# A change to a kernel

A Trainium2 kernel in raw Bass. Each change is traced through the code before it is run; then its result is given, and at the end why.

## The inputs

From the reference program:

~~~python
D_MODEL = 1024
BATCH = 1
SEQ = 512
DEPTH = 1
CHUNK = 64
EPS = 1e-6
ATTN_HEADS = 16
ATTN_KV_HEADS = 4
HEAD_DIM = 64
WINDOW = 128
WINDOW_CHUNKS = WINDOW // CHUNK
ROPE_THETA = 10000.0
Q_W = ATTN_HEADS * HEAD_DIM
KV_W = ATTN_KV_HEADS * HEAD_DIM
SSD_INNER = 2 * D_MODEL
SSD_HEAD_DIM = 64
SSD_HEADS = SSD_INNER // SSD_HEAD_DIM
SSD_GROUPS = 4
SSD_HPG = SSD_HEADS // SSD_GROUPS
SSD_STATE = 128
SSD_CONV = 4
BC_W = SSD_GROUPS * SSD_STATE
SSD_CONV_DIM = SSD_INNER + 2 * BC_W
D_FF = 2816
FFN_CONV = 3
IN_WIDTHS = (Q_W, KV_W, KV_W, SSD_INNER, SSD_CONV_DIM, SSD_HEADS, D_MODEL, D_MODEL)
D_IN = sum(IN_WIDTHS)
kernel_name = "hybrid_swa_sink_ssd_convffn_block"
_drawn_inputs = setup_inputs
def setup_inputs(seed: int = 0) -> dict:
    key = jax.random.key(seed)
    ks = jax.random.split(key, 24)
    nrm = lambda k, shape, scale: jax.random.normal(k, shape, jnp.float32) * scale
    gain = lambda k, n: 1.0 + nrm(k, (DEPTH, n), 0.05)
    dt0 = jnp.exp(jax.random.uniform(ks[6], (DEPTH, SSD_HEADS), jnp.float32,
                                     math.log(1e-3), math.log(1e-1)))
    offsets = jax.random.randint(ks[1], (BATCH, 1), 0, 4096, dtype=jnp.int32)
    return {
        "x": nrm(ks[0], (BATCH, SEQ, D_MODEL), 1.0),
        "positions": offsets + jnp.arange(SEQ, dtype=jnp.int32)[None, :],
        "mix_pre_norm": gain(ks[2], D_MODEL),
        "w_in": nrm(ks[3], (DEPTH, D_MODEL, D_IN), D_MODEL ** -0.5),
        "attn_sinks": nrm(ks[4], (DEPTH, ATTN_HEADS), 0.5),
        "ssd_conv_w": nrm(ks[5], (DEPTH, SSD_CONV, SSD_CONV_DIM), SSD_CONV ** -0.5),
        "ssd_conv_b": nrm(ks[7], (DEPTH, SSD_CONV_DIM), 0.02),
        "ssd_dt_bias": dt0 + jnp.log(-jnp.expm1(-dt0)),
        "ssd_a_log": jnp.log(jax.random.uniform(ks[8], (DEPTH, SSD_HEADS), jnp.float32, 1.0, 16.0)),
        "ssd_d": 1.0 + nrm(ks[9], (DEPTH, SSD_HEADS), 0.05),
        "ssd_norm": gain(ks[10], SSD_INNER),
        "w_attn_out": nrm(ks[11], (DEPTH, Q_W, D_MODEL), Q_W ** -0.5),
        "w_ssd_out": nrm(ks[12], (DEPTH, SSD_INNER, D_MODEL), SSD_INNER ** -0.5),
        "w_out": nrm(ks[13], (DEPTH, D_MODEL, D_MODEL), D_MODEL ** -0.5),
        "mix_post_norm": gain(ks[14], D_MODEL),
        "ffn_pre_norm": gain(ks[15], D_MODEL),
        "w_up": nrm(ks[16], (DEPTH, D_MODEL, 2 * D_FF), D_MODEL ** -0.5),
        "ffn_conv_w": nrm(ks[17], (DEPTH, FFN_CONV, 2 * D_FF), FFN_CONV ** -0.5),
        "ffn_conv_b": nrm(ks[18], (DEPTH, 2 * D_FF), 0.02),
        "w_down": nrm(ks[19], (DEPTH, D_FF, D_MODEL), D_FF ** -0.5),
        "ffn_post_norm": gain(ks[20], D_MODEL),
    }
def setup_inputs(seed=0):
    import zlib
    import numpy as np
    out = dict(_drawn_inputs(seed))
    spreads = {}
    factors = {'attn_sinks': 8.0, 'ffn_conv_b': 3.464}
    for name, (base, spread) in spreads.items():
        noise = np.random.default_rng([zlib.crc32(name.encode()), seed]).standard_normal(out[name].shape)
        drawn = base * np.exp(spread * noise) if base else spread * noise
        out[name] = __import__('jax').numpy.asarray(drawn.astype(out[name].dtype))
    for name, factor in factors.items():
        out[name] = (out[name] * factor).astype(out[name].dtype)
    return out
~~~

## The kernel

This version passes the check below. Parts that the changes do not touch are left out, as marked.

~~~python
from contextlib import ExitStack
import concourse.bass as bass
from concourse import mybir
F32 = mybir.dt.float32
F32R = mybir.dt.float32r
I32 = mybir.dt.int32
ALU = mybir.AluOpType
ACT = mybir.ActivationFunctionType
AX_X = mybir.AxisListType.X
P = 128
EPS = 1e-6
ROPE_THETA = 10000.0
# ... lines 13 to 16 left out
def hybrid_block(nc, x, positions, mix_pre_norm, w_in, attn_sinks, ssd_conv_w, ssd_conv_b, ssd_dt_bias,
                 ssd_a_log, ssd_d, ssd_norm, w_attn_out, w_ssd_out, w_out, mix_post_norm,
                 ffn_pre_norm, w_up, ffn_conv_w, ffn_conv_b, w_down, ffn_post_norm, out):
    S, D = x.shape[1], x.shape[2]
    NT, KD = S // P, D // P
    NG = 4
    HD, QH = 64, 4
    SH = 8
    QW, KW = QH * HD, HD
    XW = SH * HD
    BLK = 2048
# ... lines 28 to 59 left out
    with ctx:
        def sb(name, shape, dt=F32, where=ctx):
            return where.enter_context(nc.sbuf_tensor(name, shape, dt))
# ... lines 63 to 73 left out
        small = sb("small", [P, 64])
# ... lines 75 to 94 left out
        conv = sb("conv", [P, 6, S], where=gctx)
# ... lines 96 to 103 left out
        zg = sb("zg", [P, 4, S], where=gctx)
        ones = sb("ones", [P, P], where=gctx)
# ... lines 106 to 109 left out
        state = sb("state", [P, XW], where=gctx)
        xdtd = sb("xdtd", [P, XW], where=gctx)
        sm = sb("sm", [P, 4, QH], where=gctx)
        cb_m = qkv_sb[:, :, 0:P]
        swapped = qkv_sb[:, :, :].rearrange("p t c -> p (t c)")[:, 0:3 * S].rearrange("p (f n) -> p f n", f=3)
# ... lines 115 to 121 left out
        nrow = early[0:KD, 3 * P:4 * P]
        posi = early[0:NT, 4 * P:5 * P].bitcast(I32)
        inv = early[:, 5 * P:5 * P + HALF]
# ... lines 125 to 130 stand in the diff
        gt = sb("gt", [P, 2, S])
        tga = [gt[:, m, :] for m in range(2)]
        resid = xin
# ... lines 134 to 138 left out
        ps = ctx.enter_context(nc.psum_tensor("ps", [P, 8, 512], F32))
        S_ = {}
        for name in (
            "x_in0", "x_in1", "x_in2", "x_in3", "consts_in", "par_in", "par2_in", "posT_ok", "pool_c", "loaded0", "loaded1", "hi_done", "lo_done", "blk_done",
            "band_zero", "dve_chain", "pool_chain", "xsq", "rstd", "xn", "x3_ok", "xT_a", "xT_b", "plain_a", "plain_b", "uhi_a", "uhi_b", "u_ok", "u2_ok", "first_in", "first_hi", "first_lo", "parT_mm", "par_ok",
            "ang_ok", "rope_tab", "hp_ok",
            "qkv_mm", "qkv_sb", "roped", "va_ok", "dtabs", "dtexp", "dt_ok", "decay_mm", "decay_ok",
# ... lines 146 to 153 stand in the diff
        ):
            S_[name] = sem(name)
# ... lines 156 to 169 left out
                eng.wait_ge(s["blk_done"], G * PER_G + (3 + f // 2))
        H_TURNED = (1, 3, 4, 5)
# ... lines 172 to 179 stand in the diff
            return G * 4 + f if f < 4 else G + (INNER if f == 4 else INNER + STATE_W) // P
        def group_heads(G):
# ... lines 182 to 209 left out
        def _(sp):
# ... lines 211 to 245 left out
            def spread_sums(g, t):
                sp.wait_ge(s["fell"], 2 * (g * NT + t))
                sp.dma_start(sums_bc[:, :, :].rearrange("p h l -> p (h l)"), sums_of(g, t)[0].partition_broadcast(P)).then_inc(s["sums_in"], 16)
            def spread_growth(g, t):
# ... lines 250 to 264 stand in the diff
                for c, at, width in ((0, 0, QW), (QW, C_K, KW), (QW + KW, C_V, KW), (QKV, C_DT, NH)):
                    sp.dma_start(v[:, k, c:c + width], rows_of(w_in, 2 * r, 2, at, width)).then_inc(landed, 16)
# ... lines 267 to 270 left out
            for j, v in enumerate((ssd_dt_bias, ssd_a_log, ssd_d)):
                sp.dma_start(hp[:, j, :], v[0].partition_broadcast(P)).then_inc(s["consts_in"], 16)
            sp.dma_start(sinks[:, :], attn_sinks[0].partition_broadcast(P)).then_inc(s["consts_in"], 16)
            for g in range(NG):
                n = PER_G * g
                for r in range(2):
                    put(n + 2 + r, [(wide((n + 2 + r) % 2), rows_of(w_in, 0, KD, C_X + g * XW + 256 * r, 256))])
                if g:
                    spread_sums(g, 0)
                    sp.wait_ge(s["off_mm"], g * (NT - 1))
# ... lines 281 to 323 left out
            for b in range(KD // 2):
# ... lines 325 to 328 left out
                if b == KD // 2 - 1:
                    sp.wait_ge(s["mg_lo"], KD - 2)
                    sp.dma_start(normw[:, 0, :], mix_post_norm[0].partition_broadcast(P)).then_inc(s["res_in"], 16)
                    sp.dma_start(normw[:, 1, :], ffn_post_norm[0].partition_broadcast(P)).then_inc(s["res_in"], 16)
# ... lines 333 to 339 left out
            for h in range(2):
                sp.wait_ge(s["e_ok"], NT + h)
                sp.dma_start(out2[S - P:S, 512 * h:512 * h + 512], work[:, 2 * NT - 2 + h, :]).then_inc(s["stored"], 16)
            sp.wait_ge(s["stored"], 16 * (NT + 1))
        @block.gpsimd
        def _(pool):
            chain = [0]
            def link(ins):
                chain[0] += 1
                ins.then_inc(s["pool_chain"], 1)
                pool.wait_ge(s["pool_chain"], chain[0])
# ... lines 351 to 363 left out
            def inverse_root(dst, ssum, scale, done):
                pool.tensor_scalar(dst, ssum, scale, EPS, ALU.mult, ALU.add).then_inc(s["pool_c"], 1)
                count[0] += 1
                pool.wait_ge(s["pool_c"], count[0])
                pool.tensor_tensor(dst, dst, small[:, 0:1], ALU.pow).then_inc(s[done], 1)
            count = [HALF + 3]
            def root_x(t):
                pool.wait_ge(s["xsq"], t + 1)
                inverse_root(small[:, 8 + t:9 + t], small[:, 4 + t:5 + t], 1.0 / D, "rstd")
# ... lines 373 to 387 left out
            link(pool.tensor_tensor(r3(w0[:, 0:NA]), small[:, 12:16].unsqueeze(2).to_broadcast([P, NT, HALF]),
                                    inv[:, :].unsqueeze(1).to_broadcast([P, NT, HALF]), ALU.mult))
            link(pool.tensor_scalar(w1[:, 0:NA], w0[:, 0:NA], 1.0 / 6.283185307179586, MAGIC, ALU.mult, ALU.add))
            link(pool.tensor_scalar(w1[:, 0:NA], w1[:, 0:NA], -MAGIC, None, ALU.add))
            for c in TWO_PI:
                link(pool.tensor_scalar(w1[:, NA:2 * NA], w1[:, 0:NA], -c, None, ALU.mult))
                link(pool.tensor_tensor(w0[:, 0:NA], w0[:, 0:NA], w1[:, NA:2 * NA], ALU.add))
            link(pool.tensor_scalar(w0[:, 0:NA], w0[:, 0:NA], PI, -PI, ALU.min, ALU.max))
            link(pool.tensor_scalar(w1[:, 0:NA], w0[:, 0:NA], 0.0, None, ALU.min))
            link(pool.tensor_scalar(w1[:, NA:2 * NA], w0[:, 0:NA], 0.0, None, ALU.max))
# ... lines 398 to 407 stand in the diff
                    pool.wait_ge(s["root_ok"], G)
                    pool.wait_ge(s["o_mm"], G * NT)
# ... lines 410 to 423 left out
                for t in range(NT - 1):
                    T = G * NT + t
                    pool.wait_ge(s["decay_ok"], 1)
                    pool.wait_ge(s["st_mm"], G * (NT - 1) + t)
                    pool.wait_ge(s["xdt_ok"], T + 1)
                    pool.tensor_tensor(view(xdtd), view(xdt), dec[:, 0, t, group_heads(G)].unsqueeze(2).to_broadcast([P, SH, HD]),
                                       ALU.mult).then_inc(s["xdtd_ok"], 1)
                    pool.wait_ge(s["grow_in"], 16 * (G * (NT - 1) + t + 1))
                    pool.wait_ge(s["silu_ok"], G * 6 + 6)
                    if t:
                        pool.wait_ge(s["scaled"], G * (NT - 2) + t)
                        pool.wait_ge(s["xdt_ok"], T + 2)
                    else:
                        pool.wait_ge(s["y_mm"], T)
# ... lines 438 to 440 left out
                    pool.tensor_tensor(c_dec[:, :, :], grow_bc[:, :, :],
                                       conv[:, 5, (t + 1) * P:(t + 2) * P].unsqueeze(1).to_broadcast([P, SH, P]),
                                       ALU.mult).then_inc(s["grown"], 1)
                pool.wait_ge(s["grown"], (G + 1) * (NT - 1))
                pool.wait_ge(s["p_blocks"], G + 1)
                pool.wait_ge(s["o_mm"], (G + 1) * NT - 1)
                for i, j in P_MOVES[moved_by_act(G):]:
                    to, of = p_move(i, j)
                    pool.tensor_copy(to, of).then_inc(s["p_moved"], 1)
# ... lines 450 to 470 left out
            pool.tensor_tensor(small[:, c:c + 1], small[:, c:c + 1], small[:, 0:1], ALU.pow).then_inc(s["e_rstd"], 1)
        @block.scalar
        def _(act):
            def hi(sl, landed, n_next, width=BLK, into=None):
# ... lines 475 to 477 left out
                act.activation(whi[sl][:, 0:width] if into is None else into, raw[sl][:, 0:width], ACT.Copy).then_inc(s["hi_done"], 1)
            def square_x(t):
                act.wait_ge(x_in[t], 16)
                act.activation(junk[:, t * D:(t + 1) * D], xin[:, t, :], ACT.Square,
                               accum_out=small[:, 4 + t:5 + t]).then_inc(s["xsq"], 1)
            def u_hi(t, half):
                k = slice(4 * half, 4 * half + 4)
                act.wait_ge(s["plain_b" if half else "plain_a"], t + 1)
                act.activation(uhi[:, k, t * P:(t + 1) * P], plain(t)[:, k, :], ACT.Copy).then_inc(s["uhi_b" if half else "uhi_a"], 1)
# ... lines 487 to 489 left out
            act.activation(par[:, 0, NCP:NCP + KD], ps[:, 7, 0:KD], ACT.Copy).then_inc(s["par_ok"], 1)
            act.activation(small[:, 12:16], ps[:, 7, KD:KD + NT], ACT.Copy).then_inc(s["posT_ok"], 1)
            act.wait_ge(s["first_in"], 64)
            act.activation(whi[0][:, 0:2 * QKV0], raw[0][:, 0:2 * QKV0], ACT.Copy).then_inc(s["first_hi"], 1)
            u_hi(0, 0)
            act.wait_ge(loaded[0], 64)
            act.activation(whi[0][:, 2 * QKV0:4 * QKV0], raw[0][:, 2 * QKV0:4 * QKV0], ACT.Copy).then_inc(s["hi_done"], 1)
# ... lines 497 to 502 left out
            act.activation(xin[:, 3, :], xin[:, 3, :], ACT.Copy, scale=small[:, 11:12]).then_inc(s["x3_ok"], 1)
# ... lines 504 to 509 left out
            act.activation(par[:, 0, 0:NCP], ps[:, 3, NR1 + P:NR1 + P + NCP], ACT.Copy, scale=0.5).then_inc(s["par_ok"], 1)
            act.activation(par[:, 1, 0:KI], ps[:, 3, 0:KI], ACT.Copy, scale=0.5).then_inc(s["par_ok"], 1)
            act.activation(par[:, 1, KI:NR1], ps[:, 3, KI:NR1], ACT.Copy).then_inc(s["par_ok"], 1)
            act.activation(fcw[:, :, :].rearrange("p k t -> p (k t)")[:, 0:P], ps[:, 3, NR1:NR1 + P], ACT.Copy).then_inc(s["par_ok"], 1)
# ... lines 514 to 516 left out
            def head_parameters():
                act.wait_ge(s["consts_in"], 64)
                act.activation(hp[:, 1, :], hp[:, 1, :], ACT.Exp).then_inc(s["hp_ok"], 1)
# ... lines 520 to 528 stand in the diff
                    act.activation(conv[:, f, :], yT[:, G * 4 + f, :], ACT.Square).then_inc(s["squared"], 1)
            def split_o(k):
                act.activation(rhi[:, KD + k, :], oT[:, k, :], ACT.Copy).then_inc(s["split_hi"], 1)
            def values_out(G, t):
                act.wait_ge(s["o_mm"], G * NT + t + 1)
                act.activation(oT[:, bass.ds(G * 2, 2), t * P:(t + 1) * P],
                               bank(6, 2 * P).rearrange("p (f c) -> p f c", f=2), ACT.Copy, scale=0.5).then_inc(s["o_sb"], 1)
            def group(G):
# ... lines 537 to 539 left out
                def tap(f):
                    tile_done(act, G, f)
                    at = conv_col(G, f)
                    act.activation(conv[:, f, :], bank(4 + f % 4), ACT.Identity, scale=cw[:, TAPS - 1, at:at + 1],
                                   bias=cw[:, TAPS, at:at + 1]).then_inc(s["tapped"], 1)
                def tanh(f):
                    act.wait_ge(s["conv_ok"], G * 6 + (f + 1))
                    act.activation(tanh_c[:, f % 2, :], conv[:, f, :], ACT.Tanh).then_inc(s["tanhed"], 1)
                def turned_b():
                    act.wait_ge(s["tok_mm"], G + 1)
                    act.activation(b_tok[:, :], bank(2), ACT.Copy).then_inc(s["tok_sb"], 1)
# ... lines 551 to 557 left out
                def gains(t, half):
                    T = G * NT + t
                    if half == 0:
                        act.wait_ge(s["sums_in"], 16 * (T + 1))
                        act.wait_ge(s["decay_ok"], 1)
                        act.wait_ge(s["y_mm"], T)
# ... lines 564 to 567 left out
                    if half:
                        for q in range(2):
                            act.wait_ge(s["fell"], 2 * T + q + 1)
                            m = decay_m[:, 4 * q:4 * q + 4, :]
                            act.activation(m, m, ACT.Exp, scale=-1.0).then_inc(s["lexp"], 1)
                def skip_x(f):
                    act.wait_ge(s["hp_ok"], 3)
                    act.wait_ge(s["blocks_ok"], G * 4 + f + 1)
                    act.activation(conv[:, f, :], conv[:, f, :], ACT.Copy,
                                   scale=skip[:, G * 4 + f:G * 4 + f + 1]).then_inc(s["skip_ok"], 1)
# ... lines 578 to 584 left out
                if G == 0:
                    for t in range(NT):
# ... lines 587 to 591 left out
                        act.activation(va[0:64, t, :], ps[0:64, t, vc], ACT.Copy).then_inc(s["va_ok"], 1)
                        act.activation(va[64:128, t + 1, :], ps[64:128, t, vc], ACT.Copy).then_inc(s["va_ok"], 1)
                        act.activation(qkv_sb[:, t, 0:QKV0], bank(t, QKV0), ACT.Copy).then_inc(s["qkv_sb"], 1)
                    act.wait_ge(s["tab_mm"], 1)
                    act.activation(x_tok[0:HALF + HD, 0, :], ps[0:HALF + HD, 6, :], ACT.Copy).then_inc(s["tab_sb"], 1)
                else:
                    for f in range(3):
                        if f < 2:
                            act.wait_ge(s["qkv_mm"], 2 * G + f + 2)
                            quarter, scale = range(4), 1.0
                        else:
                            act.wait_ge(s["blk_done"], G * PER_G + 2)
                            act.activation(turned[0:HD, 2, :], ps[0:HD, 2, :], ACT.Copy).then_inc(s["v_raw"], 1)
                            quarter, scale = range(2, 4), HD ** -0.5
                        for q in quarter:
# ... lines 607 to 616 stand in the diff
                    act.activation(dtw[:, 2, :], dtw[:, 1, :], ACT.Exp, scale=-1.0).then_inc(s["dtexp"], 1)
                tap(1)
                tanh(0)
                hi_next(3)
                def halves(a):
                    return a.rearrange("p (t b c) -> p t b c", b=2, c=HD)
                if G == 0:
                    act.wait_ge(s["band_zero"], 3)
                    up_, dn_ = slice(0, HD), slice(HD, P)
                    for j in range(2):
                        act.wait_ge(s["qkT_mm"], G * 3 + (j + 1))
                        for a, r in ((0, up_), (1, dn_)):
                            for b, d in ((0, up_), (1, dn_)):
                                ins = act.activation(halves(qB[d, 2 * j + a, :])[:, :, b, :], halves(ps[r, j, :])[:, :, b, :],
                                                     ACT.Copy, scale=HD ** -0.5)
                        ins.then_inc(s["qkT_sb"], 1)
                    act.wait_ge(s["qkT_mm"], G * 3 + 3)
                    act.activation(kB[dn_, :], ps[dn_, 2, :], ACT.Copy)
                    act.activation(halves(kB[up_, :])[:, :, 0, :], halves(ps[up_, 2, :])[:, :, 0, :], ACT.Copy)
                    act.activation(halves(kB[up_, :])[:, 1:, 1, :], halves(ps[up_, 2, :])[:, 0:NT - 1, 1, :],
                                   ACT.Copy).then_inc(s["qkT_sb"], 1)
# ... lines 638 to 640 left out
                if G == 0:
                    act.wait_ge(s["decay_mm"], 1)
                    rows = [ps[:, 3, j * P:(j + 1) * P] for j in range(4)]
                    act.activation(sum_rows[:, 0, :], rows[3], ACT.Copy).then_inc(s["rows_ok"], 1)
                    act.activation(sum_rows[:, 1, :], rows[3], ACT.Exp).then_inc(s["rows_ok"], 1)
                    act.activation(sum_s[:, :, :].rearrange("p t h -> p (t h)"), rows[1], ACT.Copy)
# ... lines 647 to 651 left out
                act.wait_ge(s["yn_ok"], 4 * G)
# ... lines 653 to 656 left out
                act.wait_ge(s["grown"], G * (NT - 1))
# ... lines 658 to 667 left out
                for t in range(NT):
                    T = G * NT + t
                    def softmax_exp():
                        act.wait_ge(s["smx"], T + 1)
                        if t:
                            act.wait_ge(s["pT_mm"], p_turned(G, t))
                        else:
                            act.wait_ge(s["p_blocks"], G)
# ... lines 676 to 679 left out
                    def tanh_gate(f):
# ... lines 681 to 688 left out
                        act.activation(tanh_c[:, f % 2, :], bank(f % 2), ACT.Tanh, scale=0.5).then_inc(s["ztanh"], 1)
# ... lines 690 to 696 left out
                    def turned_p():
                        act.wait_ge(s["pT_mm"], p_turned(G, t) + 1)
                        act.activation(pT[:, :, :].rearrange("p h l -> p (h l)"), bank(4), ACT.Copy).then_inc(s["pT_sb"], 1)
                    if t == NT - 1:
                        hi_next(7, 4 * QKV if G < NG - 1 else BLK)
                        act.wait_ge(s["p_blocks"], G + 1)
                        act.wait_ge(s["o_mm"], T)
                        for i, j in P_MOVES[0:moved_by_act(G)]:
                            to, of = p_move(i, j)
                            act.activation(to, of, ACT.Copy).then_inc(s["p_moved"], 1)
# ... lines 707 to 722 left out
            act.wait_ge(s["o_sb"], NG * NT)
# ... lines 724 to 726 left out
            def split_y(k):
                act.activation(rhi[:, Y_TILE[k], :], yT[:, k, :], ACT.Copy, scale=par[:, 1, SN + k:SN + k + 1]).then_inc(s["split_hi"], 1)
            def gates_a(i):
                n = i * 2 + N_C1
                for m in range(2):
# ... lines 732 to 736 left out
                    act.activation(tga[m], bank(m), ACT.Tanh, scale=0.5).then_inc(s["ga_tanh"], 1)
# ... lines 738 to 742 left out
            square_y(NG - 1)
            gates_a(0)
# ... lines 745 to 751 stand in the diff
                hi_gate(i)
                if i == 2:
                    act.wait_ge(s["yn_ok"], KI)
# ... lines 755 to 760 left out
            with act.Fori(0, NG // 2) as i:
                for q in range(6):
# ... lines 763 to 765 left out
                    if j == 0:
                        for m in range(2):
# ... lines 768 to 772 left out
                            act.activation(tga[m], bank(4 + m), ACT.Tanh, scale=0.5).then_inc(s["gb_tanh"], 1)
            act.wait_ge(s["blk_done"], N_D - 2)
            for k in range(KD):
                act.wait_ge(s["so_ok"], k + 1)
                act.activation(uhi[:, k, :], oT[:, k, :], ACT.Copy).then_inc(s["mg_hi"], 1)
            def hi_of(n):
                hi(n % 2, 64 * (n // 2 + 1), n - 1)
            def h_hi(t, ks=range(KD)):
                k = slice(ks[0], ks[-1] + 1)
                act.wait_ge(s["h_plain"], H_TURNED[t] if ks[-1] == KD - 1 else H_TURNED[t] - 1)
                act.activation(uhi[:, k, t * P:(t + 1) * P], plain(t)[:, k, :], ACT.Copy).then_inc(s["h_hi"], 1)
            def out_square(t):
# ... lines 785 to 790 left out
                act.activation(squares[0], two(ps[:, 2 * t:2 * t + 2, :]), ACT.Square,
                               accum_out=small[:, 24 + t:25 + t]).then_inc(s["d_sq"], 1)
            def h_square(t):
# ... lines 794 to 796 left out
                act.activation(squares[1], resid[:, t, :], ACT.Square,
                               accum_out=small[:, 32 + t:33 + t]).then_inc(s["h_sq"], 1)
            def h_norm(t):
                act.wait_ge(s["h_rstd"], t + 1)
                act.activation(two(work[:, 2 * t:2 * t + 2, :]), resid[:, t, :], ACT.Copy,
                               scale=small[:, 36 + t:37 + t]).then_inc(s["hn_ok"], 1)
# ... lines 803 to 825 left out
            def up(i, first=False):
                for q in range(2):
# ... lines 828 to 843 left out
                    act.activation(rhi[:, bass.ds(J, 1), :], work[:, 3:4, :], ACT.Copy).then_inc(s["fhi_ok"], 1)
# ... lines 845 to 849 left out
            for t in range(NT - 1):
# ... lines 851 to 853 left out
                act.activation(squares[0], two(ps[:, 2 * t:2 * t + 2, :]), ACT.Square,
                               accum_out=small[:, 40 + t:41 + t]).then_inc(s["e_sq"], 1)
            for h in range(2):
# ... lines 857 to 860 left out
                act.activation(squares[1][:, 512 * h:512 * h + 512], bank(2 * NT - 2 + h), ACT.Square,
                               accum_out=small[:, 39 + NT + h:40 + NT + h]).then_inc(s["e_sq"], 1)
        @block.vector
        def _(dve):
            links = {"n": 0, "base": 0}
            def link(ins):
                links["n"] += 1
                ins.then_inc(s["dve_chain"], 1)
                dve.wait_ge(s["dve_chain"], links["base"] + links["n"])
# ... lines 870 to 879 left out
            def scale_x(t):
                dve.wait_ge(s["rstd"], t + 1)
                dve.tensor_scalar(scale_of[:, t, :], ident[:, :], small[:, 8 + t:9 + t], None, ALU.mult).then_inc(s["xn"], 1)
# ... lines 883 to 909 left out
            dve.tensor_scalar(xin[:, 2, :], xin[:, 2, :], small[:, 10:11], None, ALU.mult).then_inc(s["xn"], 1)
# ... lines 911 to 940 left out
            def finish_dt():
                dve.wait_ge(s["dtexp"], 1)
                link(dve.tensor_scalar(dtw[:, 3, :], dtw[:, 2, :], 2.0, None, ALU.add))
# ... lines 944 to 947 left out
                for d in range(15, 1, -2):
                    link(dve.scalar_tensor_tensor(out=dtw[:, 3, :], in0=dtw[:, 3, :], scalar=1.0 / d, in1=dtw[:, 5, :],
                                                  op0=ALU.add, op1=ALU.mult))
                link(dve.scalar_tensor_tensor(out=dtw[:, 3, :], in0=dtw[:, 3, :], scalar=1.0, in1=dtw[:, 4, :],
                                              op0=ALU.add, op1=ALU.mult))
                link(dve.tensor_scalar(dtw[:, 0, :], dtw[:, 0, :], 0.0, None, ALU.max))
                dts = dt_s[:, :, :].rearrange("p t h -> p (t h)")
                link(dve.scalar_tensor_tensor(out=dts, in0=dtw[:, 3, :], scalar=2.0, in1=dtw[:, 0, :], op0=ALU.mult, op1=ALU.add))
                dve.tensor_tensor(b3(adt[:, :]), dt_s[:, :, :], hp[:, 1, :].unsqueeze(1).to_broadcast([P, NT, NH]), ALU.mult).then_inc(s["dt_ok"], 1)
            def gate_y(G, between=lambda f: None):
                dve.wait_ge(s["zg_ok"], G * 4 + 4)
                dve.wait_ge(s["y_done"], G * NT + NT)
                for f in range(4):
                    y = yT[:, G * 4 + f, :]
                    dve.tensor_tensor(y, y, zg[:, f, :], ALU.mult).then_inc(s["gated"], 1)
                    between(f)
# ... lines 964 to 974 stand in the diff
                    y = yT[:, G * 4 + f, :]
                    dve.tensor_tensor(y, y, conv[:, 4, :], ALU.mult).then_inc(s["yn_ok"], 1)
            def group(G):
                Q0 = PER_G * G
                sinkg = sinks[:, G * QH:(G + 1) * QH].rearrange("p (b a) -> p a b", a=2)
                def lo_next(j, width=BLK):
                    lo((Q0 + j + 1) % 2, G * PER_G + (j + 2), width)
                def taps(f):
                    dve.wait_ge(s["tapped"], G * 6 + (f + 1))
                    at = conv_col(G, f)
                    for k in range(TAPS - 2, -1, -1):
                        sh = TAPS - 1 - k
                        ins = dve.scalar_tensor_tensor(out=conv[:, f, sh:], in0=ps[:, 4 + f % 4, 0:S - sh],
                                                       scalar=cw[:, k, at:at + 1], in1=conv[:, f, sh:], op0=ALU.mult, op1=ALU.add)
# ... lines 989 to 992 left out
                def silu(f):
                    dve.wait_ge(s["tanhed"], G * 6 + (f + 1))
                    dve.scalar_tensor_tensor(out=conv[:, f, :], in0=tanh_c[:, f % 2, :], scalar=1.0, in1=conv[:, f, :],
                                             op0=ALU.add, op1=ALU.mult).then_inc(s["silu_ok"], 1)
                def transpose_blocks(f):
                    dve.wait_ge(s["silu_ok"], G * 6 + f + 1)
                    dve.transpose(zg[:, f, :], conv[:, f, :]).then_inc(s["blocks_ok"], 1)
# ... lines 1000 to 1002 left out
                if G == 0:
                    for t in range(NT):
# ... lines 1005 to 1008 left out
                        cs = cosT[:, t, :].unsqueeze(1).unsqueeze(1).to_broadcast([P, QH + 1, 2, HALF])
                        link(dve.tensor_tensor(dst, src, cs, ALU.mult))
                        for r in range(2):
                            link(dve.tensor_tensor(tmp[:, :, r, :], src[:, :, 1 - r, :],
                                                   sinT[:, t, r, :].unsqueeze(1).to_broadcast([P, QH + 1, HALF]), ALU.mult))
                        link(dve.tensor_tensor(qk_rot[:, t, 0:QW + KW], qk_rot[:, t, 0:QW + KW], rtmp[:, :], ALU.add))
                        dve.tensor_copy(qk_rot[:, t, QW + KW:], qk_rot[:, t, QW:QW + KW]).then_inc(s["roped"], 1)
                        if t == 1:
                            lo_next(2)
                else:
# ... lines 1019 to 1022 left out
                    for f in range(2):
# ... lines 1024 to 1026 left out
                        link(dve.tensor_tensor(swapped[:, f, :], swapped[:, f, :], tables[:, 1, :], ALU.mult))
                        for a, r in ((0, up_), (1, dn_)):
                            for b, d in ((0, up_), (1, dn_)):
# ... lines 1030 to 1035 stand in the diff
                    dve.wait_ge(s["cos_ok"], 3 * G)
                    link(dve.tensor_tensor(swapped[dn_, 2, :], swapped[dn_, 2, :], tables[dn_, 1, :], ALU.mult))
                    k_cos, k_sin = chunks(turned[dn_, 2, :]), chunks(swapped[dn_, 2, :])
                    dve.tensor_tensor(kB[dn_, :], turned[dn_, 2, :], swapped[dn_, 2, :], ALU.add)
# ... lines 1040 to 1046 stand in the diff
                if G == 0:
                    finish_dt()
                taps(1)
                silu(0)
                lo_next(3)
# ... lines 1052 to 1062 left out
                lo_next(4)
# ... lines 1064 to 1076 left out
                for t in range(NT):
                    T = G * NT + t
                    c = slice(t * P, (t + 1) * P)
                    def gate(f):
                        dve.wait_ge(s["ztanh"], G * 4 + f + 1)
                        dve.scalar_tensor_tensor(out=zg[:, f, :], in0=tanh_c[:, f % 2, :], scalar=1.0, in1=bank(f % 2),
                                                 op0=ALU.add, op1=ALU.mult).then_inc(s["zg_ok"], 1)
                    def masked_gains():
# ... lines 1085 to 1088 left out
                        ins.then_inc(s["m_ok"], 1)
# ... lines 1090 to 1104 left out
                    def times_dt(t):
                        dve.wait_ge(s["y_mm"], G * NT + t)
# ... lines 1107 to 1109 left out
                        dve.tensor_tensor(h8(xdt[:, :]), h8(x_tok[:, t, :]), heads(dt_s[:, t, group_heads(G)], SH, HD), ALU.mult).then_inc(s["xdt_ok"], 1)
# ... lines 1111 to 1117 left out
                    if t == NT - 1:
                        dve.wait_ge(s["st_mm"], (G + 1) * (NT - 1))
                        dve.wait_ge(s["p_ok"], T + 1)
                        dve.transpose(xdtd[:, :], two(probs[:, :, :])).then_inc(s["p_blocks"], 1)
# ... lines 1122 to 1130 left out
                    if 0 < t < NT - 1:
                        dve.wait_ge(s["off_mm"], G * (NT - 1) + t)
                        dve.tensor_tensor(h8(state[:, :]), h8(state[:, :]), heads(dec[:, 2, t, group_heads(G)], SH, HD),
                                          ALU.mult).then_inc(s["scaled"], 1)
                        times_dt(t + 1)
                        dve.wait_ge(s["scaled"], G * (NT - 2) + t)
                        dve.wait_ge(s["st_mm"], G * (NT - 1) + (t + 1))
                        dve.tensor_tensor(state[:, :], state[:, :], bank(7), ALU.add).then_inc(s["st_ok"], 1)
                    dve.wait_ge(s["y_mm"], T + 1)
                    dve.wait_ge(s["skip_ok"], G * 4 + 4)
                    dve.tensor_tensor(yT[:, G * 4:G * 4 + 4, c], bank(2 + t % 2).rearrange("p (f c) -> p f c", f=4), conv[:, 0:4, c],
                                      ALU.add).then_inc(s["y_done"], 1)
                    if t == 0:
                        dve.wait_ge(s["st_mm"], G * (NT - 1) + 1)
                        dve.tensor_copy(state[:, :], bank(7)).then_inc(s["st_ok"], 1)
# ... lines 1146 to 1300 left out
        def _(pe):
# ... lines 1302 to 1433 left out
            def diagonal(G, t):
                T = G * NT + t
                pe.wait_ge(s["m_ok"], T + 1)
                pe.wait_ge(s["xdt_ok"], T + 1)
                if t == 0:
                    pe.wait_ge(s["y_done"], max(T - 1, 0))
                    pe.wait_ge(s["tok_sb"], G + 1)
                products(G, t, xdt, decay_m, t == 0, True).then_inc(s["y_mm"], 1)
            def turn_p(G, t):
# ... lines 1443 to 1445 left out
                ins.then_inc(s["pT_mm"], 1)
            def weigh_values(G, t):
                T = G * NT + t
                if t < NT - 1:
                    pe.wait_ge(s["pT_sb"], p_turned(G, t) + 1)
                else:
                    pe.wait_ge(s["p_moved"], len(P_MOVES) * (G + 1))
# ... lines 1453 to 1456 left out
                if t:
                    pe.wait_ge(s["o_sb"], T)
# ... lines 1459 to 1466 left out
                ins.then_inc(s["o_mm"], 1)
            def from_state(G, t):
                T = G * NT + t
                pe.wait_ge(s["st_ok"], G * (NT - 1) + t)
                pe.wait_ge(s["grown"], G * (NT - 1) + t)
                if T > 1:
                    pe.wait_ge(s["y_done"], T - 1)
                if t == 1:
                    pe.wait_ge(s["decay_ok"], 1)
# ... lines 1476 to 1487 stand in the diff
                    pe.wait_ge(s["lo_done"], G * PER_G + (j + 1))
                    return (Q0 + j) % 2
# ... lines 1490 to 1504 left out
                else:
# ... lines 1506 to 1512 left out
                    pe.wait_ge(s["y_done"], G * NT - 1)
                    half_features(0, 2).then_inc(s["blk_done"], 1)
                    block_ready(1)
                    for f in range(3):
# ... lines 1517 to 1524 stand in the diff
                        f = 2 * (j - 2) + m
                        if f == 0:
                            pe.wait_ge(s["sexp"], G * NT * (QH + 1))
                        elif f == 2:
# ... lines 1529 to 1535 stand in the diff
                conv_tiles(2)
                if G == 0:
# ... lines 1538 to 1544 left out
                if G == 0:
                    pe.wait_ge(s["dt_ok"], 1)
                    for j, (w, m) in enumerate(((above_f, adt), (tri, adt), (ones, adt), (adt, tri))):
# ... lines 1548 to 1581 left out
                for t in range(NT):
# ... lines 1583 to 1588 left out
                    if t:
                        pe.wait_ge(s["pT_sb"], p_turned(G, t))
# ... lines 1591 to 1597 left out
                    if t < NT - 1:
                        z_tile(t + 1)
                        pe.wait_ge(s["xdtd_ok"], G * (NT - 1) + t + 1)
                        if t:
                            pe.wait_ge(s["st_ok"], G * (NT - 1) + t)
# ... lines 1603 to 1605 left out
                        pe.matmul(bank(7), b_tok[:, c], xdtd[:, :], start=True, stop=True).then_inc(s["st_mm"], 1)
# ... lines 1607 to 1613 left out
            def gate_a(i, first=False):
                n = i * 2 + N_C1
                if first:
# ... lines 1617 to 1620 left out
                if first:
# ... lines 1622 to 1624 left out
                if first:
# ... lines 1626 to 1628 left out
                if first:
                    pe.wait_ge(s["y_done"], NG * NT)
                def o(k):
                    if first:
                        pe.wait_ge(s["split_lo"], O_ORDER.index(k) + 1)
# ... lines 1634 to 1647 stand in the diff
                    pe.wait_ge(s["lo_done"], i * 6 + (N_C2 + q + 1))
                    if j == 0:
                        pe.wait_ge(s["gb_tanh"], i * 4 + 2 * r)
# ... lines 1651 to 1765 left out
~~~

## The check

Each version is built for the chip and then run in the instruction-level simulator with its race detector on. The run must end, and the outputs must be finite and agree with the reference within bounds. A version can fail by a data race, a semaphore race, a deadlock, NaN or inf, wrong values, a read of memory that it has not written, or a refusal by the build. The simulator fills memory that was never written with NaN and refuses most reads of bytes that still belong to an earlier tile.

## Change 1, to the kernel above

~~~diff
--- before.py
+++ after.py
@@ -125,6 +125,8 @@
         gctx.close()
         def two(v):
             return v.rearrange("p a b -> p (a b)")
+        y_sums = conv[:, 5, 0:64]
+        y_root = conv[0:32, 5, 64:80]
         scale_of = conv[:, 0, :].rearrange("p (t c) -> p t c", t=NT)
         rhi = sb("rhi", [P, KF, S], F32R)
         rlo = sb("rlo", [P, KF, S], F32R)
@@ -146,8 +148,8 @@
             "tab_rep", "tab_mm", "tab_sb", "tab_out", "tab_in", "swap_ok", "cos_ok", "v_raw", "v_blocks", "v_ok",
             "qkT_mm", "qkT_sb", "conv_mm", "tapped", "conv_ok", "tanhed", "silu_ok", "tok_mm", "tok_sb", "blocks_ok", "moved_act", "moved_pool",
             "rows_ok", "rows_out", "sums_in", "grow_in", "fell", "lexp", "grown", "skip_ok", "cb_mm", "cbm_ok", "s_mm", "smx", "sexp", "p_ok", "z_mm", "ztanh", "zg_ok",
-            "m_ok", "pT_mm", "pT_sb", "p_blocks", "p_moved", "off_mm", "scaled", "y_mm", "y_done", "xdt_ok", "xdtd_ok", "st_mm", "st_ok", "gated", "squared", "sq_ok",
-            "norm_mm", "mean_ok", "means_out", "means_in", "root_ok", "roots_out", "roots_in", "yn_ok", "o_mm", "o_sb",
+            "m_ok", "pT_mm", "pT_sb", "p_blocks", "p_moved", "off_mm", "scaled", "y_mm", "y_done", "xdt_ok", "xdtd_ok", "st_mm", "st_ok", "gated", "squared",
+            "sq_red", "root_ok", "roots_out", "roots_in", "yn_ok", "o_mm", "o_sb",
             "split_hi", "split_lo", "ga_mm", "ga_tanh", "at_mm", "at_ok", "gb_mm", "gb_tanh", "so_mm", "so_ok",
             "mg_hi", "mg_lo", "mg_lo2", "res_in", "out_mm", "d_sq", "d_rstd", "d_h", "h_sq", "h_rstd", "hn_ok", "hT_mm", "h_plain", "h_hi", "h_ok",
             "up_mm", "ftap", "fconv", "ftanh", "f_ok", "fhi_ok", "flo_ok", "fpar_ok", "dn_mm", "e_sq", "e_rstd", "e_ok", "stored",
@@ -172,8 +174,7 @@
         O_ORDER = (1, 2, 3, 4, 5, 0, 6, 7)
         Y_TILE = tuple(range(KD)) + tuple(range(2 * KD, KF)) + tuple(range(KD, 2 * KD + KI - KF))
         cw = par[:, 0, 0:NCP].rearrange("p (k t) -> p k t", k=TAPS + 1)
-        mean_scr = nc.dram_tensor("means_scratch", (NG, NT, P), F32).ap()
-        root_scr = nc.dram_tensor("roots_scratch", (NG, P, NT), F32).ap()
+        root_scr = nc.dram_tensor("roots_scratch", (NG, S), F32).ap()
         tab_scr = nc.dram_tensor("rope_scratch", (P, 2, S), F32).ap()
         sum_scr = nc.dram_tensor("sum_rows_scratch", (2, P, P), F32).ap()
         def conv_col(G, f):
@@ -250,15 +251,10 @@
                 sp.wait_ge(s["grown"], g * (NT - 1) + t - 1)
                 sp.dma_start(grow_bc[:, :, :].rearrange("p h l -> p (h l)"), sums_of(g, t)[1].partition_broadcast(P)).then_inc(s["grow_in"], 16)
             def spread_roots(g):
-                sp.wait_ge(s["mean_ok"], g + 1)
-                sp.dma_start(mean_scr[g], conv[0:P:32, 5, 0:P]).then_inc(s["means_out"], 16)
-                sp.wait_ge(s["means_out"], 16 * (g + 1))
-                sp.wait_ge(s["root_ok"], g)
-                sp.dma_start(small[:, 16:20], mean_scr[g].rearrange("t c -> (t c)").rearrange("(p j) -> p j", j=NT)).then_inc(s["means_in"], 16)
                 sp.wait_ge(s["root_ok"], g + 1)
-                sp.dma_start(root_scr[g], small[:, 20:24]).then_inc(s["roots_out"], 16)
+                sp.dma_start(root_scr[g].rearrange("(b r) -> r b", r=32), y_root, allow_slow_non_contiguous=True).then_inc(s["roots_out"], 16)
                 sp.wait_ge(s["roots_out"], 16 * (g + 1))
-                sp.dma_start(conv[:, 4, :], root_scr[g].rearrange("p t -> (p t)").partition_broadcast(P)).then_inc(s["roots_in"], 16)
+                sp.dma_start(conv[:, 4, :], root_scr[g].partition_broadcast(P)).then_inc(s["roots_in"], 16)
             v = raw[0][:, 0:4 * QKV0].rearrange("p (k n) -> p k n", k=4)
             for r, landed in ((0, s["first_in"]), (1, loaded[0])):
                 k = slice(2 * r, 2 * r + 2)
@@ -398,10 +394,13 @@
             link(pool.tensor_tensor(w1[:, NA:2 * NA], w1[:, NA:2 * NA], w1[:, 0:NA], ALU.subtract))
             pool.tensor_scalar(w0[:, NA:2 * NA], w1[:, NA:2 * NA], -1.0, 1.5707963267948966, ALU.mult, ALU.add).then_inc(s["ang_ok"], 1)
             def root_y(G):
-                pool.wait_ge(s["means_in"], 16 * (G + 1))
-                pool.wait_ge(s["roots_out"], 16 * G)
-                link(pool.tensor_scalar(small[:, 20:24], small[:, 16:20], 4 * EPS, None, ALU.add))
-                pool.tensor_tensor(small[:, 20:24], small[:, 20:24], small[:, 0:1].to_broadcast([P, NT]), ALU.pow).then_inc(s["root_ok"], 1)
+                pool.wait_ge(s["sq_red"], G + 1)
+                for i in range(1, 4):
+                    link(pool.tensor_copy(y_sums[0:32, 16 * i:16 * i + 16], y_sums[32 * i:32 * i + 32, 0:16]))
+                link(pool.tensor_tensor(y_sums[0:32, 0:32], y_sums[0:32, 0:32], y_sums[0:32, 32:64], ALU.add))
+                link(pool.tensor_tensor(y_root, y_sums[0:32, 0:16], y_sums[0:32, 16:32], ALU.add))
+                link(pool.tensor_scalar(y_root, y_root, 1.0 / XW, 4 * EPS, ALU.mult, ALU.add))
+                pool.tensor_tensor(y_root, y_root, small[0:32, 0:1].to_broadcast([32, 16]), ALU.pow).then_inc(s["root_ok"], 1)
             def group(G):
                 if G:
                     root_y(G - 1)
@@ -520,9 +519,6 @@
                 for h in range(2):
                     rows = slice(h * HD, (h + 1) * HD)
                     act.activation(skip[rows, :], hp[rows, 2, :].rearrange("p (f a) -> p f a", a=2)[:, :, h], ACT.Copy).then_inc(s["hp_ok"], 1)
-            def mean_y(G):
-                act.wait_ge(s["norm_mm"], G + 1)
-                act.activation(conv[:, 5, 0:P], ps[:, 7, 0:P], ACT.Copy, scale=1.0 / XW).then_inc(s["mean_ok"], 1)
             def square_y(G):
                 for f in range(4):
                     act.wait_ge(s["gated"], G * 4 + f + 1)
@@ -607,10 +603,9 @@
                             to, of = slice(HALF * q, HALF * (q + 1)), slice(HALF * (q ^ 1), HALF * ((q ^ 1) + 1))
                             ins = act.activation(swapped[to, f, :], ps[of, f, :], ACT.Copy, scale=scale)
                         ins.then_inc(s["swap_ok"], 1)
-                if G:
-                    mean_y(G - 1)
                 hi_next(2)
                 act.wait_ge(s["y_mm"], G * NT)
+                act.wait_ge(s["sq_red"], G)
                 tap(0)
                 if G == 0:
                     act.wait_ge(s["dtabs"], 1)
@@ -745,7 +740,6 @@
             act.wait_ge(s["yn_ok"], KD)
             for k in range(KD):
                 split_y(k)
-            mean_y(NG - 1)
             for i in range(1, NG):
                 hi_attention(i)
                 gates_a(i)
@@ -964,11 +958,10 @@
             def sum_squares(G):
                 dve.wait_ge(s["squared"], G * 4 + 4)
                 for a, b in ((0, 1), (2, 3), (0, 2)):
-                    ins = dve.tensor_tensor(conv[:, a, :], conv[:, a, :], conv[:, b, :], ALU.add)
-                    if b != 2:
-                        link(ins)
-                    else:
-                        ins.then_inc(s["sq_ok"], 1)
+                    link(dve.tensor_tensor(conv[:, a, :], conv[:, a, :], conv[:, b, :], ALU.add))
+                link(dve.transpose(conv[:, 1, :], conv[:, 0, :]))
+                dve.wait_ge(s["grown"], (G + 1) * (NT - 1))
+                dve.tensor_reduce(y_sums[:, 0:16], conv[:, 1, :].rearrange("p (b c) -> p b c", c=32), AX_X, ALU.add).then_inc(s["sq_red"], 1)
             def normalize(G):
                 dve.wait_ge(s["roots_in"], 16 * (G + 1))
                 for f in range(4):
@@ -1030,6 +1023,7 @@
                                 ins = dve.tensor_tensor(chunks(qB[d, 2 * f + a, :])[:, :, b, :], chunks(turned[r, f, :])[:, :, b, :],
                                                         chunks(swapped[r, f, :])[:, :, b, :], ALU.add)
                         ins.then_inc(s["roped"], 1)
+                    lo_next(2)
                     dve.wait_ge(s["swap_ok"], 3 * G)
                     dve.scalar_tensor_tensor(out=turned[dn_, 2, :], in0=ps[dn_, 2, :], scalar=HD ** -0.5, in1=tables[dn_, 0, :],
                                              op0=ALU.mult, op1=ALU.mult).then_inc(s["cos_ok"], 1)
@@ -1040,7 +1034,6 @@
                     dve.tensor_tensor(chunks(kB[up_, :])[:, :, 0, :], k_cos[:, :, 0, :], k_sin[:, :, 0, :], ALU.add)
                     dve.tensor_tensor(chunks(kB[up_, :])[:, 1:, 1, :], k_cos[:, 0:NT - 1, 1, :], k_sin[:, 0:NT - 1, 1, :],
                                       ALU.add).then_inc(s["roped"], 1)
-                    lo_next(2)
                 if G == 0:
                     start_dt()
                 taps(0)
@@ -1476,12 +1469,6 @@
                     if G:
                         pe.wait_ge(s["v_ok"], V_OPS * G)
                 products(G, t, state, c_dec, True, False).then_inc(s["off_mm"], 1)
-            def norm_sums(G):
-                pe.wait_ge(s["sq_ok"], G + 1)
-                pe.wait_ge(s["st_ok"], (G + 1) * (NT - 1))
-                for t in range(NT):
-                    ins = pe.matmul(ps[32 * t:32 * t + 32, 7, 0:P], ones[:, 0:32], conv[:, 0, t * P:(t + 1) * P], start=True, stop=True)
-                ins.then_inc(s["norm_mm"], 1)
             def group(G):
                 Q0 = PER_G * G
                 def block_ready(j):
@@ -1517,8 +1504,6 @@
                         if f == 1:
                             weigh_values(G - 1, NT - 1)
                         half_features(1, f).then_inc(s["qkv_mm"] if f < 2 else s["blk_done"], 1)
-                if G:
-                    norm_sums(G - 1)
                 def conv_tiles(j):
                     sl = block_ready(j)
                     for m in range(2):
@@ -1529,7 +1514,7 @@
                             pe.wait_ge(s["o_sb"], G * NT)
                             pe.wait_ge(s["tab_sb"], 1)
                         elif f == 3:
-                            pe.wait_ge(s["mean_ok"], G)
+                            pe.wait_ge(s["st_ok"], G * (NT - 1))
                         elif f > 3:
                             pe.wait_ge(s["conv_ok"], G * 6 + (f - 3))
                         features(4 + f % 4, sl, m, u).then_inc(s["conv_mm"] if m == 0 else s["blk_done"], 1)
@@ -1634,14 +1619,12 @@
                     return rhi[:, KD + k, :], rlo[:, KD + k, :]
                 features(2, 1, 0, o, ks=O_ORDER).then_inc(s["at_mm"], 1)
                 features(3, 1, 1, o).then_inc(s["blk_done"], 1)
-                if first:
-                    norm_sums(NG - 1)
             gate_a(0, True)
             with pe.Fori(1, NG) as i:
                 gate_a(i)
             pe.wait_ge(s["o_sb"], NG * NT)
             pe.wait_ge(s["sexp"], NG * NT * (QH + 1))
-            pe.wait_ge(s["mean_ok"], NG)
+            pe.wait_ge(s["st_ok"], NG * (NT - 1))
             with pe.Fori(0, NG // 2) as i:
                 for q in range(6):
                     r, j = divmod(q, 3)
~~~

### Trace

1. The diff, hunk by hunk.
 - Names: `y_sums = conv[:, 5, 0:64]` and `y_root = conv[0:32, 5, 64:80]`, both views of `conv` plane 5.
 - Semaphores: `sq_ok`, `norm_mm`, `mean_ok`, `means_out`, `means_in` go; `sq_red` comes.
 - DRAM: `mean_scr` goes; `root_scr` becomes `(NG, S)`.
 - SP: `spread_roots` loses the means round trip and stores `y_root` through a `(b r) -> r b` view.
 - Pool: `root_y` copies across partitions, adds, scales and takes a power.
 - Act: `mean_y` goes; `tap(0)` is preceded by `act.wait_ge(s["sq_red"], G)`.
 - DVE: `sum_squares` gains a transpose and a reduce; `lo_next(2)` moves earlier for G > 0.
 - PE: `norm_sums` goes; the f == 3 wait and the wait before `pe.Fori(0, NG // 2)` become `st_ok`.

2. Arithmetic. After the three adds, `conv[p, 0, n]` holds the sum of four squares for partition p and token n. `dve.transpose` works in 32x32 blocks, as the Trainium skill's VectorE page states, so `conv[32q + r, 1, 32b + c]` becomes `conv[32q + c, 0, 32b + r]`. The reduce over c of `[P, 16, 32]` gives `y_sums[32q + r, b]`, the sum over the 32 partitions of quadrant q for token 32b + r. Columns 0:16 are thus filled on 128 partitions.

3. Pool copies for i = 1, 2, 3 take partitions 32i to 32i+31, columns 0:16, to partitions 0:32, columns 16i to 16i+15: 16:32, 32:48, 48:64. Then columns 0:32 += 32:64 gives q0+q2 and q1+q3; the next add gives all four in `y_root`. Scaling by `1.0 / XW` = 1/512 plus `4 * EPS`, then the power with `small[0:32, 0:1]`. The old path scaled by `1.0 / XW` and added `4 * EPS`: same value. The store puts row r, column b at 32b + r, the token number, and the broadcast reads 512 tokens. Values agree.

4. Operand legality on Pool. Is a copy from partitions 32:64 to 0:32 legal? Starts are 32-aligned with 32 partitions. The existing `P_MOVES` copies run `pool.tensor_copy(to, of)`, but their views are left out; the kernel's Act copies `swapped[to...]` from `ps[of...]` do move by 32-partition quarters. The skill's GPSIMD page says each core serves its own 16 partitions for ordinary operations, and that a Pool instruction reading what another core wrote needs a completion wait; every copy here goes through `link`, which waits. The source was written by DVE and `sq_red` is awaited. `y_sums` is SBUF, not PSUM. `y_root` is fp32 in and out; the tensor-scalar and power forms are the ones used before. Shapes `[32, 16]` match the broadcast.

5. `link` inside `root_y`: it uses `chain[0]` and waits the same total; six links per call (three copies, two adds, one scale) are Python-counted. The group code runs as `def group(G): if G: root_y(G - 1)`. Is it a Fori with G symbolic? `if G:` and `range` with G in Python slices show an unrolled loop on these engines; the Pool links were already inside the old `root_y`. DVE's `link` has a base; added links in `sum_squares` number three adds and a transpose, counted the same way. The final group call may sit in different code, but not in a Fori on the printed lines.

6. DVE inside `sum_squares`. Transpose input plane 0 was linked; output plane 1 was read by the first add (0,1), which is linked and complete. The reduce reads plane 1 after its link. Act's squares wrote planes 0 to 3, awaited by `squared` at `G * 4 + 4`.

7. Plane 5 writers and readers. In group G, plane 5 holds C. Pool reads `conv[:, 5, (t+1)*P:...]` for `c_dec`, finished at `grown` (G+1)*3, which DVE awaits before the reduce. Columns 0:64 are also token chunk 0 of C: do PE products read it? `cb` matmuls use C in some left-out place, `s_mm`/`cb_mm`; the old `mean_y` wrote `conv[:, 5, 0:P]` with only `norm_mm` behind it, and `norm_mm` followed `st_ok` and PE order. Here DVE must have observed the cb matmuls: `cbm_ok` is DVE's product of the masked gains, so it reads the `cb_mm` result earlier; in any event `y_done` at `G * NT + NT` precedes `gate_y`, and y matmuls come after cb on PE, which completes in order. Closed.

8. Next group overwrites plane 5 by `tap(5)` on Act. Does it wait until Pool's power and SP's read of `y_root` finish? `tap(0)` waits `sq_red` G, so planes 0 and 1 are free from the reduce. `tap(5)` comes later: `tile_done(act, G, 5)`. Old ordering: `mean_y` on Act wrote plane 5, SP read it, and `tap(5)` then overwrote, after `means_out`, closed by something. Line 653's `act.wait_ge(s["yn_ok"], 4 * G)` stands after tap(1) and the decay rows; `yn_ok` follows `roots_in`, which follows `roots_out`, which follows the read of `y_root`. Plane 4 is the roots' broadcast target, so `tap(4)` must sit after that very wait, since normalize reads plane 4. tap(5), later in sequence, has the same cover.

9. Does the SP broadcast into plane 4 race with earlier use? Plane 4 in group G is B, read by PE for cb and turned; the old path had `mean_ok` behind it, hence `norm_mm`. Now `root_ok` after `sq_red` after `y_done` full and `grown`: PE's B reads precede the y matmuls. The transpose of B into `b_tok` likewise precedes. Closed.

10. Deadlock. `act.wait_ge(s["sq_red"], G)` sits before `tap(0)`; DVE must run `sum_squares(G-1)` without needing `tap(0)` of G. DVE's call place is left out, but the diff moves `lo_next(2)` before the kB work, whereas `hi_next(2)` on Act precedes the new wait. Formerly tap(0) overwrote plane 0 only after `norm_mm`, so `sum_squares` before `taps(0)` was already required. Act's `square_y(G-1)` must precede on Act: it did, by the same old `mean_y`. `sq_red` also needs `grown` for G-1, Pool's, which Pool issues before `root_y`.

11. Pool after `root_y`: `pool.wait_ge(s["root_ok"], G)`, then `o_mm`. Does something of Pool's group G-1 end hold on group G? The tail waits `o_mm` (G+1)*NT - 1 and `p_blocks`, both old. SP: `spread_roots` now waits only `root_ok`, and `roots_out`. Pool no longer needs `roots_out` since `y_root` of G is rewritten after the reduce of G, far beyond `yn_ok` of G-1.

12. `lo_next(2)` earlier: it waits for Act's `hi_done`. Act's `hi_next(2)` follows the swap copies of f = 0, 1, 2. Those wait for `qkv_mm`, then `blk_done` G*PER_G+2. DVE at the new place has not issued the f = 2 work. Act's f = 2 swap needs PE's third half feature, which needs `weigh_values` and buffers; Act's `v_raw` too. None of the printed swap lines waits on DVE's f = 2 `cos_ok`; lines 607 and after are only copies, and `swapped` shares `qkv_sb`, free earlier. No cycle appears.

13. PSUM bank 7. f == 3 writes bank 4 + 3 = 7. Previously it waited `mean_ok` G; the last readers now are DVE's state adds, `st_ok` G*3. Each group gives three increments: t = 0 copy, t = 1 and 2 adds. Equal. The wait before `pe.Fori(0, NG // 2)` is for `st_ok` 12, last of all; bank 7 is otherwise used by f = 7 transcripts only. Lost transitive cover: `mean_ok` also stood for `sq_ok`; do PE writes need it? PE writes banks, not `conv`, and the `features` calls of `gate_a` use banks 0 to 3.

14. Tail for G = 3. `rhi` aliases memory of the closed `gctx`, including `conv`. Act formerly passed `mean_y(3)` after split_y(0..7), with rhi writes already made before it; later `act.wait_ge(s["yn_ok"], KI)` guards further splits. Early `split_y` writes of eight planes formerly coexisted with live `conv`, so those do not cover it. The new live bytes, plane 1 and plane 5 columns 0:80, lie within `conv`, previously live until `yn_ok`. `root_y(3)` on Pool reads `small[:, 0:1]`, long written. The `resid`/`small` 16:24 users lose nothing.

15. Weighing: every traced path closes. The riskiest new access is the write of `y_sums` over C in plane 5, closed by `dve.wait_ge(s["grown"], (G + 1) * (NT - 1))`. Residual risk lies in the left-out call places of `sum_squares` and `tap(5)`. The forecast is a pass.

Verdict before the run: it passes the check (chance of passing: 77 in 100).

### Result

The version passed the check. It also gave the right result on a Trainium2 chip.

## Why change 1 passed

A near version failed with a data race:

~~~text
RaceCondition: Single-core race (core 0)
WRITE(conv) without proper synchronization with prior op READ(conv) which is DVE instruction #168, but this WRITE is only synchronized with DVE instructions through #164.
Prior Instruction I-2565 : DVE StreamTranspose wait:S[dve_chain]>=74 out=[dt.float32@conv_set+512:[[3072, 128], [1, 512]]] in=[dt.float32@conv_set:[[3072, 128], [1, 512]]]  update:S[dve_chain]++1
[cut]
~~~

From that version to this one:

~~~diff
--- before.py
+++ after.py
@@ -606,9 +606,9 @@
                 hi_next(2)
                 act.wait_ge(s["y_mm"], G * NT)
+                act.wait_ge(s["sq_red"], G)
                 tap(0)
                 if G == 0:
                     act.wait_ge(s["dtabs"], 1)
                     act.activation(dtw[:, 2, :], dtw[:, 1, :], ACT.Exp, scale=-1.0).then_inc(s["dtexp"], 1)
-                act.wait_ge(s["sq_red"], G)
                 tap(1)
                 tanh(0)
~~~

The easiest place to break is plane 0 of `conv`. For group G > 0, Act's `tap(0)` writes `conv[:, 0, :]`, while DVE's `sum_squares(G - 1)` still uses that plane: it adds into plane 0, then runs `link(dve.transpose(conv[:, 1, :], conv[:, 0, :]))`. The old `mean_y(G - 1)` stood ahead of `tap(0)` and waited on `norm_mm`, which followed the squares' sum. Removing it removed that order. The new `act.wait_ge(s["sq_red"], G)` restores it: `sq_red` is raised by the `tensor_reduce`, issued after `link` has waited for the transpose.

The near version had the same wait after `tap(0)`. Its message names the prior read as the DVE StreamTranspose, reading `conv_set` and writing `conv_set+512`, that is plane 0 into plane 1. The later write is cut off; it is likely `tap(0)`, because `tap(1)` already came after the wait. Its cover of DVE only "through #164" ends before the adds.

The rule is in the message: a write needs proper synchronization with the prior read of another engine. In this version `sq_red` gives it for planes 0 and 1.

The trace in hindsight. The forecast was right. Step 8 decided it: "`tap(0)` waits `sq_red` G, so planes 0 and 1 are free from the reduce". Step 15 instead ranked the `y_sums` write as riskiest, which the near run does not show.

False steps:
- Step 5: "added links in `sum_squares` number three adds and a transpose". Two adds were already linked, so the added links are two: the (0, 2) add and the transpose.
- Step 7: "`cbm_ok` is DVE's product of the masked gains". `masked_gains` raises `m_ok`.
- Step 13: "bank 7 is otherwise used by f = 7 transcripts only". The convolution's f ends at 5, and `ps[:, 7, 0:KD]` is also read.
- Step 8: "Line 653's `act.wait_ge(s["yn_ok"], 4 * G)`". By the printed line marks it is line 652; the wait itself is as quoted.
- Step 15: the `y_sums` write over C "closed by" the `grown` wait. The Pool reads that `grown` counts begin at column P of plane 5, outside `y_sums` at columns 0:64; the cover for token chunk 0 is the `y_done` argument of step 7.

Steps 7, 8, 10 and 12 rested on left-out lines: the cb order, the place of `tap(5)`, the call of `sum_squares` and the body of `lo`. The pass settles that no race or deadlock was found there.

To carry over. When a change removes a step whose wait also held back a later write to the same buffer, check that the new wait stands before the first overwriting instruction, here `tap(0)` and not `tap(1)`, and that its increment comes after the last reader.
